# A change to a kernel

A Trainium2 kernel in raw Bass. Each change is traced through the code before it is run; then its result is given, and at the end why.

## The inputs

From the reference program:

~~~python
D_MODEL = 1024
BATCH = 1
SEQ = 256
DEPTH = 1
DEC_BATCH = 8
DEC_SEQ = 1
PAST_LEN = 2048
PAGE_SIZE = 128
MLA_HEADS = 8
Q_LORA = 256
KV_LORA = 128
QK_NOPE = 128
QK_ROPE = 64
V_HEAD = 128
ROPE_THETA = 10000.0
ATTN_SCALE = (QK_NOPE + QK_ROPE) ** -0.5
Q_BLOCK = 128
GLA_HEADS = 4
GLA_DK = 128
GLA_DV = 256
GLA_RANK = 16
GLA_TAU = 16.0
GLA_CHUNK = 64
N_MEM = 256
MEM_HEADS = 4
MEM_HEAD_DIM = 128
N_EXPERTS = 32
TOP_K = 4
D_FF = 1024
SWIGLU_LIMIT = 7.0
SWIGLU_ALPHA = 1.702
EPS = 1e-6
MLA_V_WIDTH = MLA_HEADS * V_HEAD
GLA_K_WIDTH = GLA_HEADS * GLA_DK
GLA_V_WIDTH = GLA_HEADS * GLA_DV
MEM_WIDTH = MEM_HEADS * MEM_HEAD_DIM
IN_SPLITS = (Q_LORA, KV_LORA, QK_ROPE, GLA_K_WIDTH, GLA_K_WIDTH, GLA_V_WIDTH, GLA_V_WIDTH, GLA_RANK, D_MODEL, D_MODEL)
D_IN = Q_LORA + KV_LORA + QK_ROPE + 2 * GLA_K_WIDTH + 2 * GLA_V_WIDTH + GLA_RANK + 2 * D_MODEL
kernel_name = "hybrid_mla_gla_moe_decode_step"
~~~

The reference program's inputs, by name, type and shape:

~~~text
x_prompt: float32 [1, 256, 1024]
x_sample: float32 [8, 1, 1024]
cache_kv_latent: float32 [1, 160, 128, 128]
cache_k_rope: float32 [1, 160, 128, 64]
state_gla: float32 [1, 8, 4, 128, 256]
cache_mem_k: float32 [1, 8, 256, 4, 128]
cache_mem_v: float32 [1, 8, 256, 4, 128]
page_table: int32 [8, 16]
mem_prompt: float32 [1, 256, 1024]
g_attn: float32 [1, 1024]
w_in: float32 [1, 1024, 5584]
g_q: float32 [1, 256]
g_kv: float32 [1, 128]
w_uq: float32 [1, 256, 1536]
w_uk: float32 [1, 128, 8, 128]
w_uv: float32 [1, 128, 8, 128]
w_a2: float32 [1, 16, 512]
b_a: float32 [1, 512]
g_gla: float32 [1, 256]
w_o_mla: float32 [1, 1024, 1024]
w_o_gla: float32 [1, 1024, 1024]
w_out: float32 [1, 1024, 1024]
g_mem: float32 [1, 1024]
w_mk: float32 [1, 1024, 512]
w_mv: float32 [1, 1024, 512]
g_cross: float32 [1, 1024]
w_mq: float32 [1, 1024, 512]
w_mo: float32 [1, 512, 1024]
g_ffn: float32 [1, 1024]
w_router: float32 [1, 1024, 32]
b_router: float32 [1, 32]
w_gate_up: float32 [1, 32, 1024, 2048]
b_gate_up: float32 [1, 32, 2048]
w_down: float32 [1, 32, 1024, 1024]
b_down: float32 [1, 32, 1024]
g_final: float32 [1024]
~~~

## The kernel

This version passes the check below. Parts that the changes do not touch are left out, as marked.

~~~python
from contextlib import ExitStack
import numpy as np
import concourse.bass as bass
from concourse import mybir
ALU = mybir.AluOpType
ACT = mybir.ActivationFunctionType
F32 = mybir.dt.float32
I32 = mybir.dt.int32
U32 = mybir.dt.uint32
AX = mybir.AxisListType.X
P = 128
D = 1024
KC = D // P
PROMPT, SAMPLE = 256, 8
T = PROMPT + SAMPLE
TILES = [(0, 128), (128, 128), (256, 8)]
H_MLA, NOPE, ROPE, LORA = 8, 128, 64, 128
H_GLA, DK, DV, CH = 4, 128, 256, 64
NCH = PROMPT // CH
H_MEM, NMEM = 4, 256
# ... lines 21 to 24 left out
EPS = 1e-6
# ... lines 26 to 31 left out
C_CQ, C_CKV, C_KR, C_GQ, C_GK, C_GV, C_GG, C_GA, C_ZM, C_ZG = 0, 256, 384, 448, 960, 1472, 2496, 3520, 3536, 4560
GAINS = {"g_attn": 0, "g_mem": 8, "g_cross": 16, "g_ffn": 24, "g_final": 32, "g_q": 40, "g_kv": 42, "g_gla": 43, "b_a": 45}
N_GAINS = 49
# ... lines 35 to 41 left out
A_NORMED, A_TABLE = 19840, 19840 + KC * T
# ... lines 43 to 85 left out
LIN = (["cq0", "cq1", "ckv", "kr", "rotk"] + [f"mk{h}" for h in range(4)] + ["mv0", "mv1"]
# ... lines 87 to 90 left out
       + [f"kv{n}" for n in range(8)] + ["gg6", "gg7", "spick"]
       + [f"go{n}" for n in range(4)]
       + [f"zm{c}" for c in range(8)] + [f"zg{c}" for c in range(8)]
       + [f"om{c}" for c in range(8)] + [f"og{c}" for c in range(8)] + [f"wo{c}" for c in range(8)]
# ... lines 95 to 103 stand in the diff
        + [n for u in range(16) for n in TURN_AT_UNIT.get(u, []) + [f"pt{u}"]]
        + ["ko0", "ko1"] + [f"gt{h}" for h in range(4)]
        + [f"xk{b}_{g}" for b in range(8) for g in range(2)] + ["xp0", "xp1", "xst", "xp2", "xp3"]
        + [f"hn{2 * tt + g}" for g in range(2) for tt in range(3)] + ["cwt"])
TI = {n: i for i, n in enumerate(TURN)}
RING = [("in_a", "kr"), ("mk", "mk3"), ("mv", "mv1"), ("uq", "qr7"), ("gv0", "gv3"), ("gq", "gq3"), ("gk", "gk3"), ("gv1", "gv7"),
        ("uv", "uv7"), ("gg0", "gg3"), ("gg1", "gg7"), ("zm0", "zm3"), ("zm1", "zm7"), ("zg0", "zg3"), ("zg1", "zg7"),
        ("om0", "om3"), ("om1", "om7"), ("og0", "og3"), ("og1", "og7"), ("wo0", "wo3"), ("wo1", "wo7"), ("mq", "mq3"), ("mo", "mo7")]
# ... lines 112 to 119 left out
def build(nc, ins, outs, consts, gains):
# ... lines 121 to 125 left out
    with ctx:
        sems = {}
        def S(name):
            if name not in sems:
                sems[name] = ctx.enter_context(nc.semaphore("s_" + name))
            return sems[name]
        def sb(name, n, dt=F32, p=P):
            return ctx.enter_context(nc.sbuf_tensor(name, [p, n], dt))
        B = [ctx.enter_context(nc.psum_tensor(f"bank{i}", [P, 512], F32)) for i in range(8)]
# ... lines 135 to 139 left out
        gT = sb("gains_t", N_GAINS)
        rstd2 = sb("rstd_two", T)[:].rearrange("p (o t) -> p o t", t=T)
        A = sb("arena", ARENA)
        normed = A[:, A_NORMED:A_NORMED + KC * T]
# ... lines 144 to 148 left out
        ident, ones = con("ident"), con("ones")
# ... lines 150 to 154 left out
        def view(o, n, b=None):
            v = A[:, o:o + n]
            return v if b is None else v.rearrange("p (a b) -> p a b", b=b)
# ... lines 158 to 161 left out
        h_T = resid[:].rearrange("p (c t) -> p c t", t=T)
        n_T = normed.rearrange("p (c t) -> p c t", t=T)
# ... lines 164 to 172 left out
        cq, ckvT, krT, rotk = small(2 * T, T), small(T), small(T), small(T)
        rstd = small(T, T)
# ... lines 175 to 192 left out
        def lin_bank(name):
            return B[LI[name] % 4]
# ... lines 195 to 198 left out
        def turn_bank(name):
            return KEY_BANKS[turn_bank_number(TI[name])]
        def turn_sem(name):
            return S("turned_by_dve" if TI[name] % 2 == 0 else "turned_by_act")
        def turned(eng, name):
            eng.wait_ge(turn_sem(name), TI[name] // 2 + 1)
        def lin_done(eng, name):
            eng.wait_ge(S("product_out"), LI[name] + 1)
        def lin_full(eng, name):
            eng.wait_ge(S("product_full"), LI[name] + 1)
# ... lines 209 to 215 stand in the diff
        x_tok = xview(0, 3072, D)
        m_tok = xview(3072, 2048, D)
# ... lines 218 to 223 stand in the diff
        o_past = xview(7728, 256, 128)
        att = [xview(6144 + 256 * i, 256) for i in range(2)]
        attT = [xview(6656 + 256 * i, 256, 128) for i in range(2)]
        nmx = xview(7168, 48)
        UNITS = [(h, qb, (qb + 1) * 128) for h in range(H_MLA) for qb in range(2)]
        gqT, gkT = view(15408, 1056, T), view(15408 + 1056, 1056, T)
        gla, gb = view(2048, 1056, T), view(2048 + 1056, 1056, T)
# ... lines 231 to 247 left out
        Kx = view(11520, 8192).rearrange("p (b t n) -> p b t n", b=8, t=2)
        KxT = [view(10496 + 1024 * b, 1024, NMEM) for b in range(8)]
        Vx = [xview(1024 * b, 1024, 512) for b in range(8)]
# ... lines 251 to 289 left out
        def hn_parts(i):
            tt, g = i // 2, i % 2
            n = TILES[tt][1]
            src = turn_bank(f"hn{i}")[0:n, :].rearrange("t (p k) -> t k p", k=KC)
            parts = [(0, 0, KC)] if tt < 2 else [(0, 0, 4), (32, 4, KC)]
# ... lines 295 to 298 left out
        def _(sp):
            def into(n, nk, cols):
                return slot(n)[:, 0:nk * cols].rearrange("p (c n) -> p c n", c=nk)
            trunk = {"in_a": (w_cols(w_in, 0, 448), 8, 448), "mk": (w_cols(w_mk, 0, 512), 8, 512), "mv": (w_cols(w_mv, 0, 512), 8, 512),
                     "uq": (w_cols(w_uq, 0, 1536), 2, 1536),
                     "uv": (w_uv[0].rearrange("r h v -> r (h v)")[:, None, :], 1, 1024),
                     "gq": (w_cols(w_in, C_GQ, 512), 8, 512), "gk": (w_cols(w_in, C_GK, 512), 8, 512),
                     "mq": (w_cols(w_mq, 0, 512), 8, 512), "mo": (w_cols(w_mo, 0, 1024), 4, 1024)}
            for half in range(2):
                for name, w, at in (("gv", w_in, C_GV), ("gg", w_in, C_GG), ("zm", w_in, C_ZM), ("zg", w_in, C_ZG),
# ... lines 309 to 318 stand in the diff
                elif before_in_slot(n):
                    lin_full(sp, RING[before_in_slot(n)[-1]][1])
# ... lines 321 to 329 stand in the diff
                sp.dma_start(slot(n).rearrange("p (c n) -> p c n", n=rows.shape[-1]), rows).then_inc(S(f"slot{n}_loaded"), 16)
            def gate_up_of(e, j):
                if isinstance(e, int):
                    return w_gate_up[0, e].rearrange("(p c) n -> p c n", p=P)[:, 2 * j:2 * j + 2, :]
# ... lines 334 to 366 left out
            lin_full(sp, last_reader[2])
            load_expert(2, gate_up_of(0, 2))
            lin_full(sp, "xs")
            load_expert(6, gate_up_of(0, 3))
            lin_full(sp, "xpv1")
            load_expert(4, gate_up_of(1, 0))
# ... lines 373 to 379 stand in the diff
            sp.wait_ge(S("turn_full"), TI["hn5"] + 1)
            for h in range(2):
                load_expert(DOWN_SLOT[h], down_of(0, h))
            loads_of_pass(0)
            sp.wait_ge(S("npass"), 1)
            npass = sp.value_load(whole[0:1, 0:1], min_val=1, max_val=MAX_PASS)
            with sp.If(npass > 1):
# ... lines 387 to 391 left out
            sp.wait_ge(S(f"slot{DOWN_SLOT[0]}_used"), npass * N_DOWN)
            r = GAINS["g_final"]
            sp.dma_start(g_rows, gains[r:r + KC, :].rearrange("(o c) p -> o (c p)", o=1).to_broadcast([P, D])).then_inc(S("g_rows"), 16)
            for tt, (t0, n) in enumerate(TILES):
                dst = y_prompt[0, t0:t0 + n, :] if tt < 2 else y_sample[:, 0, :]
                sp.wait_ge(S("y_rows_out"), tt + 1)
                sp.dma_start(dst, y_tok[0:n, tt, :]).then_inc(S("y_stored"), 16)
            sp.wait_ge(S("y_stored"), 48)
        @block.gpsimd
# ... lines 401 to 406 stand in the diff
            pool.dma_start(b_r[:], b_router).then_inc(S("small_loaded"), 16)
            lat_rows = cache_lat[0].rearrange("n (g t) r -> (n g) (t r)", g=16)
            rope_rows = cache_rope[0].rearrange("n (g t) r -> (n g) (t r)", g=16)
# ... lines 410 to 435 left out
            for n in range(4, 16):
                pool.wait_ge(S("turn_full"), TI[f"K{n - 4}_2"] + 1)
                gather_past(n, True)
            for n in range(16):
                if n < 4:
                    pool.wait_ge(S("turn_full"), TI[f"K{n + 12}_2"] + 1)
# ... lines 442 to 455 left out
                store_state(b)
            pool.wait_ge(S("states_done"), 1)
            pool.dma_start(o_state_p[0, 0].rearrange("h k v -> k h v"), states[:, :, NCH - 1, :]).then_inc(S("state_p_out"), 16)
# ... lines 459 to 468 stand in the diff
            for j in range(4):
                pool.dma_start(b_gu[32 * j:32 * j + 32, :], b_gate_up[0, :, 512 * j:512 * j + 512]).then_inc(S("b_gate_up"), 16)
            pool.wait_ge(S("stored"), 16 * 7)
# ... lines 472 to 474 left out
        def _(pe):
            order = [0, 0]
            def open_bank(name):
                assert LIN[order[0]] == name, name
                order[0] += 1
                if LI[name] >= 4:
                    pe.wait_ge(S("product_out"), LI[name] - 3)
            def lin(name, parts, width, m=P):
                open_bank(name)
                for j, (l, r) in enumerate(parts):
                    mm = nc.tensor.matmul(lin_bank(name)[0:m, 0:width], l, r, start=(j == 0), stop=(j == len(parts) - 1))
                mm.then_inc(S("product_full"), 1)
            def turn(name, parts):
                assert TURN[order[1]] == name, name
                order[1] += 1
                i = TI[name]
                if i == KEY_TURNS[2]:
                    lin_done(pe, "own1")
                earlier = [j for j in range(i) if turn_bank_number(j) == turn_bank_number(i)]
                if earlier:
                    pe.wait_ge(turn_sem(name), earlier[-1] // 2 + 1)
                for at, src in parts:
                    k, m = src.shape[0], src.shape[-1]
                    r = src.base_partition()
                    mm = nc.tensor.transpose(turn_bank(name)[0:m, at:at + k], src, ident[r:r + k, r:r + k])
                mm.then_inc(S("turn_full"), 1)
            def norm(k, src, nchunk, width, groups=1):
                pe.wait_ge(S("squares"), squares_before(k) + 1)
                for g in range(groups):
                    for c in range(nchunk):
                        mm = nc.tensor.matmul(B[4 + g][:, 0:width], ones, src[:, (g * nchunk + c) * width:(g * nchunk + c + 1) * width],
                                              start=(c == 0), stop=(c == nchunk - 1))
                mm.then_inc(S("square_sums"), 1)
            def norm_chunk(k, c, width=T):
                pe.wait_ge(S("squares"), squares_before(k) + c + 1)
                mm = nc.tensor.matmul(B[4][:, 0:width], ones, squares[:, c * width:(c + 1) * width], start=(c == 0), stop=(c == KC - 1))
                if c == KC - 1:
# ... lines 512 to 556 stand in the diff
                lin(f"mv{t}", [(memT[:, k, t * P:(t + 1) * P], w("mv", 8, 512)[:, k, :]) for k in range(KC)], 512)
            norm(4, squares, 1, T)
            normed_done(pe, 3)
            w_ready(pe, "uq")
            for h in range(H_MLA):
                lin(f"qn{h}", [(w("uq", 2, 1536)[:, k, 192 * h:192 * h + 128], cq[:, k, :]) for k in range(2)], T)
# ... lines 563 to 580 left out
            for g in range(2):
# ... lines 582 to 587 left out
                mm.then_inc(S("product_full"), 1)
            turned(pe, "ckvt")
            for g in range(2):
# ... lines 591 to 594 left out
                mm.then_inc(S("product_full"), 1)
# ... lines 596 to 620 left out
            def turn_probs(g):
                pe.wait_ge(S("past_exp"), g + 1)
                for c in range(4):
                    turn(f"P{g}_{c}", [(128 * t, past[:, g, 512 * c + 128 * t:512 * c + 128 * t + 128]) for t in range(4)])
            for q in range(4):
                for j in range(4):
                    turn_keys(4 * q + j)
                turned(pe, f"K{4 * q + 3}_1")
                turned(pe, f"K{4 * q + 3}_2")
                for c in range(2):
# ... lines 631 to 636 stand in the diff
            early(1)
            lin_done(pe, "ga")
            for h in range(H_GLA):
                lin(f"la{h}", [(w_a2_sb[:, 128 * h:128 * h + 128], ga)], T)
# ... lines 641 to 673 left out
            def past_values(i):
# ... lines 675 to 684 left out
                mm.then_inc(S("product_full"), 1)
# ... lines 686 to 731 left out
            for tt in range(2):
                name = f"A{tt}"
                open_bank(name)
                for h in range(H_GLA):
                    for odd in range(2):
                        t0 = P * tt + CH * odd
                        mm = nc.tensor.matmul(lin_bank(name)[CH * odd:CH * odd + CH, CH * h:CH * h + CH], gkT[:, h, t0:t0 + CH],
                                              gqT[:, h, t0:t0 + CH], start=True, stop=True)
                mm.then_inc(S("product_full"), 1)
# ... lines 741 to 745 left out
            for h in range(H_GLA):
                for odd in range(2):
                    open_bank(f"kv{2 * h + odd}")
                for tt in range(2):
                    for odd in range(2):
# ... lines 751 to 753 left out
                        if tt == 1:
                            mm.then_inc(S("product_full"), 1)
# ... lines 756 to 761 left out
            mm.then_inc(S("product_full"), 1)
            pe.wait_ge(S("gla_scores"), 1)
            pe.wait_ge(S("states_done"), 1)
            for tt in range(2):
                for pair in range(2):
# ... lines 767 to 780 left out
                    mm.then_inc(S("product_full"), 1)
# ... lines 782 to 790 left out
            turned(pe, "gt2")
            turned(pe, "gt3")
            pe.wait_ge(S("gla_gated"), 2)
            for half in range(2):
                project([f"og{c}" for c in range(4 * half, 4 * half + 4)], f"og{half}", 8, 512, gla_out)
            pe.wait_ge(S("merged"), 8)
            for c in range(KC):
# ... lines 798 to 804 stand in the diff
            w_ready(pe, "mq")
            for h in range(4):
                open_bank(f"mq{h}")
                for k in range(KC):
                    if h == 0:
                        if k == KC - 1:
                            norm_chunk(5, k)
# ... lines 812 to 814 left out
                mm.then_inc(S("product_full"), 1)
# ... lines 816 to 827 left out
            def sample_scores():
# ... lines 829 to 832 left out
                for g in range(2):
                    for h in range(H_MEM):
                        for j in range(4):
                            a = 32 * (16 * g + 4 * j + h)
                            mm = nc.tensor.matmul(lin_bank("xs")[32 * j:32 * j + 32, 0:NMEM], xq_wide[:, a:a + 32], KxT[4 * g + j][:, h, :],
                                                  start=(g + h == 0), stop=(g + h == 4))
                mm.then_inc(S("product_full"), 1)
            def sample_values(g):
                open_bank(f"xpv{g}")
# ... lines 842 to 848 stand in the diff
            lin_done(pe, "mq1")
            memory_scores(0)
            memory_scores(1)
# ... lines 852 to 871 left out
            mm.then_inc(S("product_full"), 1)
# ... lines 873 to 889 left out
            for tt, (t0, n) in enumerate(TILES):
                open_bank(f"lt{tt}")
                nc.tensor.matmul(lin_bank(f"lt{tt}")[0:n, 0:NE + 1], rstd2[0:64, 0, t0:t0 + n], ident[0:64, 0:NE + 1], start=True, stop=False)
                nc.tensor.matmul(lin_bank(f"lt{tt}")[0:n, 0:NE], ones[0:1, 0:n], b_r[:], start=False, stop=True).then_inc(S("product_full"), 1)
# ... lines 894 to 899 left out
                nc.tensor.matmul(out, con("before"), take[:, tt, :], start=(tt == 0), stop=True)
            for tt in range(3):
                mm = nc.tensor.matmul(lin_bank("rk")[:, 3 * NE:4 * NE], ones, take[:, tt, :], start=(tt == 0), stop=(tt == 2))
            mm.then_inc(S("product_full"), 1)
# ... lines 904 to 938 left out
            def down_rows(n, p, e, at=None):
                pe.wait_ge(S("hT"), n + 1)
                pe.wait_ge(S("y_rows"), 2 * n + 4)
                for k in range(KC):
                    h, c = k // 4, k % 4
                    j = DOWN_SLOT[h] if at is None else at[h]
                    if c == 0:
                        pe.wait_ge(S(f"slot{j}_loaded"), 16 * (p * N_DOWN + e + 1 if at is None else (p + 1) * (NE // 2 + 1) + trunk_loads(j)))
# ... lines 947 to 1023 left out
            for c in range(KC):
                pe.wait_ge(S("added"), npass * (8 * NE // 2) + max(c - 1, 0))
                nc.tensor.matmul(B[5 + c % 2][:, 0:T], y_rows[:, 128 * c:128 * c + 128], wselT, start=True, stop=True).then_inc(S("scattered"), 1)
# ... lines 1027 to 1032 left out
        def _(act):
            order = [0]
            steps = [0]
            def link(ins):
                steps[0] += 1
                ins.then_inc(S("act_step"), 1)
                act.wait_ge(S("act_step"), steps[0])
            def out(name, dst, func=ACT.Copy, m=P, width=T, src=None, **kw):
                assert LIN[order[0]] == name, name
                order[0] += 1
                lin_full(act, name)
                nc.scalar.activation(dst, lin_bank(name)[0:m, 0:width] if src is None else src, func, **kw).then_inc(S("product_out"), 1)
            def gain(c, n, name):
                act.wait_ge(S("resid_added"), KC * n + c + 1)
                nc.scalar.activation(n_T[:, c, :], h_T[:, c, :], ACT.Copy, scale=gT[:, GAINS[name] + c:GAINS[name] + c + 1]).then_inc(S("gained"), 1)
            def turn_out(name, parts):
                assert TI[name] % 2 == 1, name
                act.wait_ge(S("turn_full"), TI[name] + 1)
                for dst, m, (a, b) in parts:
                    ins = nc.scalar.copy(dst, turn_bank(name)[0:m, a:b])
                ins.then_inc(S("turned_by_act"), 1)
# ... lines 1054 to 1074 stand in the diff
            for t in range(2):
                out(f"mv{t}", memv[:, t, :], width=512)
            root(4, rstd)
            for h in range(H_MLA):
                out(f"qn{h}", big2[:, h, :])
            for h in range(H_MLA):
                out(f"qr{h}", big3[0:64, h, :], m=ROPE)
# ... lines 1082 to 1103 left out
            def past_exp(g):
                act.wait_ge(S("past_bias"), g + 1)
                nc.scalar.activation(past_own[:, g:g + 1], past_max[:, g, 4:5], ACT.Exp, bias=past_bias[:, g:g + 1], scale=ATTN_SCALE)
                nc.scalar.activation(past[:, g, :], past[:, g, :], ACT.Exp, bias=past_bias[:, g:g + 1], scale=ATTN_SCALE,
                                     accum_out=past_sum[:, g:g + 1]).then_inc(S("past_exp"), 1)
# ... lines 1109 to 1123 left out
            def early(*numbers):
                for n in numbers:
                    if n < len(EARLY):
                        group, c = EARLY[n][:2], int(EARLY[n][2])
                        dst = {"gv": gvT, "gq": gqT, "gk": gkT}[group]
# ... lines 1129 to 1136 left out
            def decay_step(u):
# ... lines 1138 to 1147 left out
                if u == 7:
                    nc.scalar.activation(ge[:, :, PROMPT:T], gla[:, :, PROMPT:T], ACT.Exp, scale=1.0 / 16).then_inc(S("decays"), 1)
# ... lines 1150 to 1152 left out
                if u == 9:
                    nc.scalar.activation(gb[:, :, 0:PROMPT], gb[:, :, 0:PROMPT], ACT.Exp, scale=-1.0 / 16).then_inc(S("k_factors"), 1)
            def rows_of_unit(u):
                for name in TURN_AT_UNIT.get(u, []):
                    if TI[name] % 2:
                        if name == "ks":
                            dst, m = ks_tok, 8
                        else:
                            n = int(name[1])
                            c, g = n // 2, n % 2
                            dst, m = (v_tok[:, c, 512 * g:512 * g + 512], P) if n < 4 else (vs_tok[:, 512 * g:512 * g + 512], 8)
                        turn_out(name, [(dst, m, (0, 512))])
            def unit_exp(u):
                kw = UNITS[u][2]
                act.wait_ge(S("shifted"), u + 1)
                nc.scalar.activation(att[u % 2][:, 0:kw], att[u % 2][:, 0:kw], ACT.Exp, bias=nmx[:, u:u + 1],
                                     accum_out=nmx[:, 16 + u:17 + u]).then_inc(S("exped"), 1)
# ... lines 1170 to 1175 left out
            for u in range(16):
# ... lines 1177 to 1181 left out
                for name in AT_UNIT.get(u, []):
# ... lines 1183 to 1187 left out
                    else:
                        out(name, big2[:, :, PROMPT + 4 * i:PROMPT + 4 * i + 4],
                            src=lin_bank(name)[:, 0:32].rearrange("p (j h) -> p h j", j=4))
# ... lines 1191 to 1195 left out
            nc.scalar.activation(gla_junk[:, 0:DV], SCORE_BANK[:, 0:DV], ACT.Square, accum_out=gla_sum[:, 8:9]).then_inc(S("o_sample_squared"), 1)
# ... lines 1197 to 1203 left out
            nc.scalar.activation(o_smp, SCORE_BANK[:, 0:DV], ACT.Copy, scale=gla_scale[:, 8:9]).then_inc(S("o_sample"), 1)
# ... lines 1205 to 1212 left out
            out("spick", gla_out.rearrange("p (h j) t -> p j h t", j=2)[:, :, :, PROMPT:T],
                src=lin_bank("spick")[:, 0:64].rearrange("p (j h b) -> p j h b", j=2, h=H_GLA))
            for n in range(4):
                tt, pair = n // 2, n % 2
                lin_full(act, f"go{n}")
                for j in range(2):
                    i = 2 * n + j
                    nc.scalar.activation(gla_junk[:, DV * i:DV * i + DV], lin_bank(f"go{n}")[:, DV * j:DV * j + DV], ACT.Square,
                                         accum_out=gla_sum[:, i:i + 1]).then_inc(S("gla_squared"), 1)
# ... lines 1222 to 1224 left out
            for c in range(KC):
                out(f"zm{c}", sig_zm[:, c, :], ACT.Sigmoid)
                if c == 3:
                    for h in range(H_GLA):
                        if TI[f"gt{h}"] % 2:
                            act.wait_ge(S("turn_full"), TI[f"gt{h}"] + 1)
                            for j in range(2):
                                ins = nc.scalar.activation(gla_out[:, 2 * h + j, 0:PROMPT], turn_bank(f"gt{h}")[:, DV * j:DV * j + DV], ACT.Copy,
                                                           scale=gT[:, GAINS["g_gla"] + j:GAINS["g_gla"] + j + 1])
                            ins.then_inc(S("turned_by_act"), 1)
# ... lines 1235 to 1278 left out
            def rows_out(g):
                for tt in range(3):
                    i = 2 * tt + g
                    if TI[f"hn{i}"] % 2:
                        act.wait_ge(S("turn_full"), TI[f"hn{i}"] + 1)
                        for dst, src in hn_parts(i):
                            ins = nc.scalar.copy(dst, src)
                        ins.then_inc(S("turned_by_act"), 1)
# ... lines 1287 to 1302 left out
            def gathered(g):
                act.wait_ge(S("gathered"), g + 1)
                for half in range(2):
                    nc.scalar.copy(xg[:, 4 * half:4 * half + 4, :].rearrange("p a b -> p (a b)"), B[2 + 3 * half][:]).then_inc(S("x_pair"), 1)
            def hidden_out(n):
                act.wait_ge(S("hidden_turned"), n + 1)
                nc.scalar.copy(hT.rearrange("p a b -> p (a b)"), B[3][:]).then_inc(S("hT"), 1)
            def sigmoid(n):
                act.wait_ge(S("gate"), n + 1)
                nc.scalar.activation(sg, gate, ACT.Sigmoid, scale=1.702).then_inc(S("sigmoid"), 1)
# ... lines 1313 to 1320 left out
            def expert_pair(q, p, first):
# ... lines 1322 to 1332 left out
                nc.scalar.copy(wselT, B[6][:, 0:T]).then_inc(S("weights_copied"), 1)
# ... lines 1334 to 1349 left out
            for g in range(2):
                for tt, (_, n) in enumerate(TILES):
                    i = 3 * g + tt
                    act.wait_ge(S("sum_rows"), i + 1)
                    nc.scalar.activation(y_junk[0:n, i, :], Y_BANK[tt][g][0:n, :], ACT.Square, scale=float(D ** -0.5),
                                         accum_out=y_mean[0:n, 2 * tt + g:2 * tt + g + 1]).then_inc(S("sum_squared"), 1)
            for tt, (_, n) in enumerate(TILES):
                act.wait_ge(S("inverse"), 7 + tt)
                nc.scalar.activation(y_mean[0:n, 6 + tt:7 + tt], y_mean[0:n, 6 + tt:7 + tt], ACT.Sqrt).then_inc(S("rstd"), 1)
            assert order[0] == len(LIN)
        @block.vector
        def _(dve):
            V = nc.vector
            steps = [0]
            def link(ins):
                steps[0] += 1
                ins.then_inc(S("dve_step"), 1)
                dve.wait_ge(S("dve_step"), steps[0])
            def turn_out(name, parts):
                assert TI[name] % 2 == 0, name
                dve.wait_ge(S("turn_full"), TI[name] + 1)
                for dst, m, (a, b) in parts:
                    ins = V.tensor_copy(dst, turn_bank(name)[0:m, a:b])
                ins.then_inc(S("turned_by_dve"), 1)
            def square(src, dst):
                V.tensor_tensor(dst, src, src, ALU.mult).then_inc(S("squares"), 1)
# ... lines 1376 to 1382 stand in the diff
                V.reciprocal(rs[:, :, 0:width], rs[:, :, 0:width]).then_inc(S("inverse"), 1)
                dve.wait_ge(S("rstd"), k)
                for c in range(nchunk * groups):
                    r = GAINS[gain] + c % nchunk
                    V.scalar_tensor_tensor(out=dst[:, c, :], in0=src[:, c, :], scalar=gT[:, r:r + 1], in1=rs[:, c // nchunk, 0:width],
                                           op0=ALU.mult, op1=ALU.mult).then_inc(S("normed"), 1)
            def inverse_of_mean(heads):
# ... lines 1390 to 1396 stand in the diff
            def flat(v):
                return v.rearrange("p a b -> p (a b)")
            def bc(v, shape):
                return v.to_broadcast(shape)
            V.memset(krT[64:128, :], 0.0)
# ... lines 1402 to 1425 stand in the diff
            lin_done(dve, "rotk")
            V.tensor_tensor(krT[0:64, :], krT[0:64, :], con("cos", 64), ALU.mult)
            link(V.tensor_tensor(rotk[0:64, :], rotk[0:64, :], con("sin", 64), ALU.mult))
            V.tensor_tensor(krT[0:64, :], krT[0:64, :], rotk[0:64, :], ALU.add).then_inc(S("k_roped"), 1)
            square(ckvT, squares[:, 0:T])
            scale_by_rms(4, ckvT[:, None, :], ckvT[:, None, :], "g_kv", 1, T, LORA, rstd)
            turn_out("mkt0", [(squares[:, 0:512], P, (0, 512))])
# ... lines 1433 to 1436 left out
            V.tensor_tensor(big3[0:64], big3[0:64], big5[0:64], ALU.add).then_inc(S("q_roped"), 1)
# ... lines 1438 to 1454 left out
            def past_offset(g):
# ... lines 1456 to 1458 left out
                V.tensor_scalar(past_bias[:, g:g + 1], past_bias[:, g:g + 1], ATTN_SCALE, None, ALU.mult).then_inc(S("past_bias"), 1)
# ... lines 1460 to 1463 left out
            def past_total(g):
                dve.wait_ge(S("past_exp"), g + 1)
                link(V.tensor_tensor(past_sum[:, g:g + 1], past_sum[:, g:g + 1], past_own[:, g:g + 1], ALU.add))
                V.reciprocal(past_inv[:, g:g + 1], past_sum[:, g:g + 1]).then_inc(S("past_inv"), 1)
            def past_out(g):
# ... lines 1469 to 1473 left out
                V.tensor_scalar(o_past[:, g, :], o_past[:, g, :], past_inv[:, g:g + 1], None, ALU.mult).then_inc(S("o_past"), 1)
# ... lines 1475 to 1489 left out
            def unit_scores(u):
                h, qb, kw = UNITS[u]
                dve.wait_ge(S("scores"), u + 1)
                if u >= 2:
                    dve.wait_ge(S("turn_full"), TI[f"pt{u - 2}"] + 1)
# ... lines 1495 to 1499 left out
            def unit_probs(u):
# ... lines 1501 to 1504 left out
                V.tensor_scalar(s, s, nmx[:, 32 + u:33 + u], None, ALU.mult).then_inc(S("probs"), 1)
# ... lines 1506 to 1509 left out
            def recurrence_step(u):
# ... lines 1511 to 1513 left out
                if u in (4, 5):
                    for h in (2 * u - 8, 2 * u - 7):
                        V.tensor_tensor_scan(gb[:, h, 0:PROMPT], con("carry"), gla[:, h, 0:PROMPT], 0.0, ALU.mult, ALU.add).then_inc(S("cumulated"), 1)
# ... lines 1517 to 1526 left out
                if u == 10:
                    lin_done(dve, "gk3")
                    dve.wait_ge(S("k_factors"), 1)
                    V.tensor_tensor(gtmp[:, :, pr], gtmp[:, :, pr], gkT[:, :, pr], ALU.mult).then_inc(S("gla_kout"), 1)
                if u == 11:
                    V.tensor_tensor(gkT[:, :, pr], gkT[:, :, pr], gb[:, :, pr], ALU.mult).then_inc(S("gla_qk"), 1)
                if u in (12, 13):
                    turned(dve, "ks")
                    for b in range(4 * u - 48, 4 * u - 44):
                        V.tensor_scalar(k_rows[:, b, :], ks_tok, ident[64:72, 64 + b:65 + b], None, ALU.mult).then_inc(S("k_rows"), 1)
# ... lines 1537 to 1539 left out
                for name in TURN_AT_UNIT.get(u, []):
                    if TI[name] % 2 == 0:
                        if name == "ks":
                            dst, m = ks_tok, 8
                        else:
                            n = int(name[1])
                            c, g = n // 2, n % 2
                            dst, m = (v_tok[:, c, 512 * g:512 * g + 512], P) if n < 4 else (vs_tok[:, 512 * g:512 * g + 512], 8)
# ... lines 1548 to 1555 left out
            for b in range(8):
# ... lines 1557 to 1560 left out
                for h in range(4):
                    ins = V.scalar_tensor_tensor(out=st[:, h, :], in0=st[:, h, :], scalar=ge[:, h, t:t + 1],
# ... lines 1563 to 1569 left out
            V.tensor_tensor(AT3, AT3, bc(con("upto")[:, None, :], [P, 8, CH]), ALU.mult).then_inc(S("gla_scores"), 1)
# ... lines 1571 to 1574 left out
            for c in range(1, NCH):
                for h in range(4):
                    ins = V.scalar_tensor_tensor(out=states[:, h, c, :], in0=states[:, h, c - 1, :], scalar=ge[:, h, CH * c + CH - 1:CH * c + CH],
# ... lines 1578 to 1595 left out
            for h in range(H_GLA):
                if TI[f"gt{h}"] % 2 == 0:
                    dve.wait_ge(S("turn_full"), TI[f"gt{h}"] + 1)
                    for j in range(2):
                        ins = V.scalar_tensor_tensor(out=gla_out[:, 2 * h + j, 0:PROMPT], in0=turn_bank(f"gt{h}")[:, DV * j:DV * j + DV],
# ... lines 1601 to 1707 left out
            for tt in range(3):
                ins = V.tensor_tensor(which[:, tt], bc(con("count")[:, None, 0:NE], each[:1] + each[2:]), bc(top_f[:, tt, :, None], each[:1] + each[2:]), ALU.is_equal)
# ... lines 1710 to 1719 left out
            for tt in range(3):
                ins = V.tensor_tensor(which[:, tt], which[:, tt], bc(e4[:, tt, :, None], each[:1] + each[2:]), ALU.mult)
# ... lines 1722 to 1805 left out
            def rows_of_result(tt, n):
                dve.wait_ge(S("rstd"), 7 + tt)
                for g in range(2):
                    a = slice(512 * g, 512 * g + 512)
                    ins = V.scalar_tensor_tensor(out=y_tok[0:n, tt, a], in0=Y_BANK[tt][g][0:n, :], scalar=y_mean[0:n, 6 + tt:7 + tt],
# ... lines 1811 to 1823 left out
def kernel(**inputs):
# ... lines 1825 to 1827 left out
    arrays, ins = {}, []
    for name in [n for n in _INS if n not in GAINS]:
        a = np.ascontiguousarray(inputs[name])
        arrays[f"in_{name}"] = a
        ins.append(nc.dram_tensor(f"in_{name}", a.shape, mybir.dt.from_np(a.dtype), kind="ExternalInput").ap())
    rows = np.concatenate([np.ascontiguousarray(inputs[name]).reshape(-1, P) for name in GAINS])
    arrays["in_gains"] = rows
    gains = nc.dram_tensor("in_gains", rows.shape, F32, kind="ExternalInput").ap()
# ... lines 1836 to 1842 left out
~~~

## The check

Each version is built for the chip and then run in the instruction-level simulator with its race detector on. The run must end, and the outputs must be finite and agree with the reference within bounds. A version can fail by a data race, a semaphore race, a deadlock, NaN or inf, wrong values, a read of memory that it has not written, or a refusal by the build. The simulator fills memory that was never written with NaN and refuses most reads of bytes that still belong to an earlier tile.

## Change 1, to the kernel above

~~~diff
--- before.py
+++ after.py
@@ -95,9 +95,9 @@
        + [f"mq{h}" for h in range(4)] + ["xs", "xh0", "xh1", "xh2", "xpv0", "xpv1", "xh3", "xpick"]
        + [f"mo{c}" for c in range(8)] + ["lg", "lt0", "lt1", "lt2", "rk"])
 LI = {n: i for i, n in enumerate(LIN)}
-NORM_CHUNKS = {1: KC, 2: KC, 3: 2, 4: 1, 5: 0, 6: 0}
-BY_CHUNK = (1, 2, 5, 6)
-TURN = ([f"x{c}" for c in range(8)] + ["gains0", "gains1", "uk0", "uk1"] + [f"m{c}" for c in range(8)]
+NORM_CHUNKS = {1: 1, 2: 0, 3: 2, 4: 1, 5: 0, 6: 0}
+BY_CHUNK = (5, 6)
+TURN = (["gains0", "gains1"] + [f"m{c}" for c in range(8)] + ["uk0", "uk1"]
         + ["mkt0", "mkt1", "ckvt", "krt"]
         + [f"K{n}_{g}" for n in range(12) for g in range(3)] + [f"P0_{c}" for c in range(4)]
         + [f"K{n}_{g}" for n in range(12, 16) for g in range(3)] + [f"P1_{c}" for c in range(4)]
@@ -209,7 +209,7 @@
         def normed_done(eng, k, c=None):
             eng.wait_ge(S("normed"), sum(NORM_CHUNKS[j] for j in range(1, k)) + (NORM_CHUNKS[k] if c is None else c + 1))
         def squares_before(k):
-            return sum(KC if j in BY_CHUNK else 1 for j in range(1, k))
+            return sum(KC if j in BY_CHUNK else 1 for j in range(3, k))
         def w_ready(eng, name):
             n = RI[name]
             eng.wait_ge(S(f"slot{RING_SLOT[n]}_loaded"), 16 * (len(before_in_slot(n)) + 1))
@@ -218,6 +218,9 @@
         memT = xview(5120, 2048, NMEM)
         gain_rows = view(4160 + 512, 128)
         wuk = view(10496, 1024)
+        X_BANK = [B[i] for i in (0, 1, 2, 3, 7, 4, 5, 6)]
+        row_sums = view(14806, 5)
+        square_junk = [view(a, 1024) for a in (8384, 9408, 16432, 17456, 11520)]
         lat = [xview(1024 * i, 1024, 128) for i in range(4)]
         rop = [xview(4096 + 512 * i, 512) for i in range(4)]
         pv = xview(7216, 512, 128)
@@ -309,10 +312,10 @@
                                     ("om", w_o_mla, 0), ("og", w_o_gla, 0), ("wo", w_out, 0)):
                     trunk[f"{name}{half}"] = (w_cols(w, at + 512 * half, 512), 8, 512)
             sp.dma_start(C[:], consts[:, 0:KEPT]).then_inc(S("units_loaded"), 16)
+            sp.dma_start(gain_rows[0:N_GAINS, :], gains).then_inc(S("gains_loaded"), 16)
             for tt, (t0, n) in enumerate(TILES):
                 src = x_prompt[0, t0:t0 + n, :] if tt < 2 else x_sample[:, 0, :]
                 sp.dma_start(x_tok[0:n, tt, :], src).then_inc(S("x_loaded"), 16)
-            sp.dma_start(gain_rows[0:N_GAINS, :], gains).then_inc(S("gains_loaded"), 16)
             for n, (name, _) in enumerate(RING):
                 if name == "zm0":
                     sp.wait_ge(S("kv_sample"), 8)
@@ -321,9 +324,9 @@
                 src, nk, cols = trunk[name]
                 sp.dma_start(into(RING_SLOT[n], nk, cols), src).then_inc(S(f"slot{RING_SLOT[n]}_loaded"), 16)
                 if name == "in_a":
+                    sp.dma_start(m_tok, mem_prompt[0].rearrange("(t p) d -> p t d", p=P)).then_inc(S("mem_loaded"), 16)
                     sp.dma_start(table, consts[:, KEPT:]).then_inc(S("const_loaded"), 16)
                     sp.dma_start(wuk, w_uk[0].rearrange("r h n -> r (h n)")).then_inc(S("uk_loaded"), 16)
-                    sp.dma_start(m_tok, mem_prompt[0].rearrange("(t p) d -> p t d", p=P)).then_inc(S("mem_loaded"), 16)
             def load_expert(n, rows, used=None):
                 if used is not None:
                     sp.wait_ge(S(f"slot{n}_used"), used)
@@ -373,7 +376,7 @@
             load_expert(5, gate_up_of(1, 1))
             lin_full(sp, last_reader[0])
             load_expert(0, gate_up_of(1, 2))
-            sp.wait_ge(S("square_sums"), 6)
+            sp.wait_ge(S("square_sums"), 5)
             sp.wait_ge(S("stored"), 16 * 7)
             load_expert(7, gate_up_of(1, 3))
             lin_full(sp, "lg")
@@ -401,6 +404,7 @@
         def _(pool):
             pool.dma_start(pages[0:16, 0:8].bitcast(I32), page_table.rearrange("b j -> j b"), allow_slow_non_contiguous=True)\
                 .then_inc(S("pages_loaded"), 16)
+            pool.wait_ge(S("x_loaded"), 48)
             pool.dma_start(w_ga.rearrange("p (c n) -> p c n", c=KC), w_cols(w_in, C_GA, 16)).then_inc(S("small_loaded"), 16)
             pool.dma_start(w_a2_sb, w_a2[0]).then_inc(S("small_loaded"), 16)
             pool.dma_start(w_r.rearrange("p (c n) -> p c n", c=KC), w_router[0].rearrange("(c p) n -> p c n", p=P)).then_inc(S("small_loaded"), 16)
@@ -459,10 +463,10 @@
             pool.wait_ge(S("state_p_out"), 16)
             lin_full(pool, "og0")
             for b in range(8):
-                pool.dma_start(Kx[:, b], mem_k_in[0, b].rearrange("(t p) h d -> p t (h d)", p=P)).then_inc(S(f"xkeys{b}"), 16)
-            lin_full(pool, "wo7")
+                pool.dma_start(Kx[:, b], mem_k_in[0, b].rearrange("(t p) h d -> p t (h d)", p=P)).then_inc(S(f"memory{b}"), 16)
+            pool.wait_ge(S("turn_full"), TI["xk7_0"] + 1)
             for b in range(8):
-                pool.dma_start(Vx[b], mem_v_in[0, b].rearrange("(t p) h d -> p t (h d)", p=P)).then_inc(S(f"xvalues{b}"), 16)
+                pool.dma_start(Vx[b], mem_v_in[0, b].rearrange("(t p) h d -> p t (h d)", p=P)).then_inc(S(f"memory{b}"), 16)
             lin_full(pool, "xpv0")
             pool.wait_ge(S("y_rows"), 4)
             pool.dma_start(y_rows[0:32, :], b_down[0]).then_inc(S("b_down"), 16)
@@ -512,45 +516,58 @@
                     mm.then_inc(S("square_sums"), 1)
             def w(name, nk, cols):
                 return slot(RING_SLOT[RI[name]])[:, 0:nk * cols].rearrange("p (c n) -> p c n", c=nk)
-            def project(names, ring_name, nk, cols, rhs, width=T, m=P, first=0, norm_of_rhs=None):
+            def project(names, ring_name, nk, cols, rhs, width=T, m=P, first=0):
                 w_ready(pe, ring_name)
                 for j, name in enumerate(names):
                     a = first + m * j
                     open_bank(name)
                     for k in range(nk):
-                        if norm_of_rhs is not None and j == 0:
-                            normed_done(pe, norm_of_rhs, k)
                         mm = nc.tensor.matmul(lin_bank(name)[0:m, 0:width], w(ring_name, nk, cols)[:, k, a:a + m], rhs[:, k, 0:width],
                                               start=(k == 0), stop=(k == nk - 1))
                     mm.then_inc(S("product_full"), 1)
             pe.wait_ge(S("units_loaded"), 16)
-            pe.wait_ge(S("x_loaded"), 48)
-            for c in range(KC):
-                turn(f"x{c}", [(t0, x_tok[0:n, tt, c * P:(c + 1) * P]) for tt, (t0, n) in enumerate(TILES)])
-                if c >= 3:
-                    norm_chunk(1, c - 3)
             pe.wait_ge(S("gains_loaded"), 16)
             turn("gains0", [(0, gain_rows[0:32, :])])
             turn("gains1", [(0, gain_rows[32:N_GAINS, :])])
-            for c in range(5, KC):
-                norm_chunk(1, c)
+            pe.wait_ge(S("x_loaded"), 48)
+            for c in range(KC):
+                if c >= 6:
+                    turned(pe, f"gains{c - 6}")
+                for tt, (t0, n) in enumerate(TILES):
+                    mm = nc.tensor.transpose(X_BANK[c][:, t0:t0 + n], x_tok[0:n, tt, c * P:(c + 1) * P], ident[0:n, 0:n])
+                mm.then_inc(S("x_turned"), 1)
+            def input_product(name, a, m):
+                pe.wait_ge(S("x_copied"), LI[name] + 1)
+                open_bank(name)
+                for k in range(KC):
+                    if name == "cq0":
+                        pe.wait_ge(S("x_gained"), k + 1)
+                    mm = nc.tensor.matmul(lin_bank(name)[0:m, 0:T], w("in_a", 8, 448)[:, k, a:a + m], n_T[:, k, :], start=(k == 0), stop=(k == KC - 1))
+                mm.then_inc(S("product_full"), 1)
+            w_ready(pe, "in_a")
+            input_product("cq0", 0, P)
+            input_product("cq1", P, P)
+            input_product("ckv", C_CKV, P)
+            pe.wait_ge(S("x_copied"), KC)
+            pe.wait_ge(S("rstd"), 1)
+            for tt, (t0, n) in enumerate(TILES):
+                mm = nc.tensor.matmul(B[4][:, t0:t0 + n], row_sums[0:n, tt:tt + 1].to_broadcast([n, P]), ident[0:n, 0:n], start=True, stop=True)
+            mm.then_inc(S("square_sums"), 1)
+            input_product("kr", C_KR, ROPE)
+            pe.wait_ge(S("mem_scaled"), 1)
+            for c in range(KC):
+                turn(f"m{c}", [(128 * t, m_tok[:, t, c * P:(c + 1) * P]) for t in range(2)])
             pe.wait_ge(S("pages"), 1)
             pe.wait_ge(S("const_loaded"), 16)
             nc.tensor.matmul(SCORE_BANK[:, 0:8], con("spread", 16), pages[0:16, 8:16], start=True, stop=True).then_inc(S("page_rows"), 1)
             pe.wait_ge(S("uk_loaded"), 16)
             for g in range(2):
                 turn(f"uk{g}", [(128 * j, wuk[:, (4 * g + j) * 128:(4 * g + j + 1) * 128]) for j in range(4)])
-            pe.wait_ge(S("mem_loaded"), 16)
-            for c in range(KC):
-                turn(f"m{c}", [(128 * t, m_tok[:, t, c * P:(c + 1) * P]) for t in range(2)])
-            project(["cq0", "cq1"], "in_a", 8, 448, n_T, norm_of_rhs=1)
-            for c in range(KC):
-                norm_chunk(2, c, NMEM)
-            project(["ckv"], "in_a", 8, 448, n_T, first=256)
-            lin("kr", [(w("in_a", 8, 448)[:, k, C_KR:C_KR + ROPE], n_T[:, k, :]) for k in range(KC)], T, ROPE)
             lin_done(pe, "kr")
             lin("rotk", [(con("rot", 64), krT[0:64, :])], T, ROPE)
-            project([f"mk{h}" for h in range(4)], "mk", 8, 512, memT, NMEM, norm_of_rhs=2)
+            turned(pe, "m6")
+            turned(pe, "m7")
+            project([f"mk{h}" for h in range(4)], "mk", 8, 512, memT, NMEM)
             norm(3, squares, 2, T)
             w_ready(pe, "mv")
             for t in range(2):
@@ -631,6 +648,7 @@
                     past_scores(2 * q, c)
                 if q == 2:
                     turn_probs(0)
+            normed_done(pe, 1)
             early(0)
             pe.wait_ge(S("small_loaded"), 64)
             lin("ga", [(w_ga[:, 16 * k:16 * k + 16], n_T[:, k, :]) for k in range(KC)], T, 16)
@@ -798,7 +816,7 @@
                 project([f"wo{c}"], f"wo{c // 4}", 8, 512, mla_out, first=128 * (c % 4))
                 if c >= 2:
                     norm_chunk(5, c - 2)
-                pe.wait_ge(S(f"xkeys{c}"), 16)
+                pe.wait_ge(S(f"memory{c}"), 16)
                 for g in range(2):
                     turn(f"xk{c}_{g}", [(NMEM * i + P * t, Kx[:, c, t, P * (2 * g + i):P * (2 * g + i) + P]) for i in range(2) for t in range(2)])
             norm_chunk(5, 6)
@@ -842,7 +860,7 @@
                 for t in range(2):
                     for j in range(4):
                         if t == 0:
-                            pe.wait_ge(S(f"xvalues{4 * g + j}"), 16)
+                            pe.wait_ge(S(f"memory{4 * g + j}"), 32)
                         mm = nc.tensor.matmul(lin_bank(f"xpv{g}")[32 * j:32 * j + 32, :], xsT[:, t, 32 * j:32 * j + 32],
                                               Vx[4 * g + j][:, t, :], start=(t == 0), stop=(t == 1))
                 mm.then_inc(S("product_full"), 1)
@@ -1054,21 +1072,35 @@
             def root(k, dst):
                 act.wait_ge(S("inverse"), k)
                 nc.scalar.activation(dst, dst, ACT.Sqrt).then_inc(S("rstd"), 1)
+            turn_out("gains1", [(gT[:, 32:N_GAINS], P, (0, N_GAINS - 32))])
+            turned(act, "gains0")
+            for c in range(KC):
+                act.wait_ge(S("x_turned"), c + 1)
+                nc.scalar.activation(n_T[:, c, :], X_BANK[c][:, 0:T], ACT.Copy, scale=gT[:, GAINS["g_attn"] + c:GAINS["g_attn"] + c + 1])\
+                    .then_inc(S("x_gained"), 1)
+            def square_rows(i, src, n):
+                nc.scalar.activation(square_junk[i][0:n, :], src, ACT.Square, scale=float(D ** -0.5), accum_out=row_sums[0:n, i:i + 1])\
+                    .then_inc(S("token_sums"), 1)
+            def root_of_rows(k, parts):
+                act.wait_ge(S("inverse"), k)
+                for cols, n in parts:
+                    ins = nc.scalar.activation(row_sums[0:n, cols], row_sums[0:n, cols], ACT.Sqrt)
+                ins.then_inc(S("rstd"), 1)
+            act.wait_ge(S("x_loaded"), 48)
+            for tt, (_, n) in enumerate(TILES):
+                square_rows(tt, x_tok[0:n, tt, :], n)
+            root_of_rows(1, [(slice(0, 2), P), (slice(2, 3), SAMPLE)])
+            act.wait_ge(S("mem_loaded"), 16)
+            for t in range(2):
+                square_rows(3 + t, m_tok[:, t, :], P)
+            root_of_rows(2, [(slice(3, 5), P)])
             for c in range(1, KC, 2):
-                turn_out(f"x{c}", [(h_T[:, c, :], P, (0, T))])
-            turn_out("gains1", [(gT[:, 32:N_GAINS], P, (0, N_GAINS - 32))])
-            act.wait_ge(S("square_sums"), 1)
+                act.wait_ge(S("turn_full"), TI[f"m{c}"] + 1)
+                nc.scalar.activation(memT[:, c, :], turn_bank(f"m{c}")[:, 0:NMEM], ACT.Copy, scale=gT[:, GAINS["g_mem"] + c:GAINS["g_mem"] + c + 1])\
+                    .then_inc(S("turned_by_act"), 1)
             turn_out("uk1", [(ukT[:, 512:1024], P, (0, 512))])
-            root(1, rstd)
-            for c in range(1, KC, 2):
-                turn_out(f"m{c}", [(memT[:, c, :], P, (0, NMEM))])
-            for c in range(2):
-                out(f"cq{c}", cq[:, c, :])
-            out("ckv", ckvT)
-            act.wait_ge(S("rope_cleared"), 1)
-            out("kr", krT[0:64, :], m=ROPE)
+            order[0] += 4
             out("rotk", rotk[0:64, :], m=ROPE)
-            root(2, rstd[:, :, 0:NMEM])
             for h in range(4):
                 out(f"mk{h}", memk[:, h, :], width=NMEM)
             root(3, rstd)
@@ -1376,7 +1408,7 @@
             def square_chunk(src, c, width):
                 V.tensor_tensor(squares[:, c * width:(c + 1) * width], src, src, ALU.mult).then_inc(S("squares"), 1)
             def scale_by_rms(k, src, dst, gain, nchunk, width, dim, rs, groups=1):
-                dve.wait_ge(S("square_sums"), k)
+                dve.wait_ge(S("square_sums"), k - 1)
                 for g in range(groups):
                     ins = V.tensor_scalar(rs[:, g, 0:width], B[4 + g][:, 0:width], 1.0 / dim, EPS, ALU.mult, ALU.add)
                 link(ins)
@@ -1390,7 +1422,7 @@
                 link(V.tensor_scalar(gla_scale[:, heads], gla_sum[:, heads], 1.0 / DV, EPS, ALU.mult, ALU.add))
                 V.reciprocal(gla_scale[:, heads], gla_scale[:, heads]).then_inc(S("gla_inverse"), 1)
             def inverse_of_squares(k, dim, rs):
-                dve.wait_ge(S("square_sums"), k)
+                dve.wait_ge(S("square_sums"), k - 1)
                 link(V.tensor_scalar(rs, B[4][:, 0:T], 1.0 / dim, EPS, ALU.mult, ALU.add))
                 V.reciprocal(rs, rs).then_inc(S("inverse"), 1)
                 dve.wait_ge(S("rstd"), k)
@@ -1402,24 +1434,42 @@
             V.memset(big3[64:128, :, :], 0.0).then_inc(S("rope_cleared"), 1)
             dve.wait_ge(S("pages_loaded"), 16)
             V.tensor_copy(pages[0:16, 8:16], pages[0:16, 0:8].bitcast(I32)).then_inc(S("pages"), 1)
+            turn_out("gains0", [(gT[:, 0:32], P, (0, 32))])
             for c in range(KC):
-                if c % 2 == 0:
-                    turn_out(f"x{c}", [(h_T[:, c, :], P, (0, T))])
-                turned(dve, f"x{c}")
-                square_chunk(h_T[:, c, :], c, T)
-            turn_out("gains0", [(gT[:, 0:32], P, (0, 32))])
+                dve.wait_ge(S("x_gained"), c + 1)
+                V.tensor_copy(h_T[:, c, :], X_BANK[c][:, 0:T]).then_inc(S("x_copied"), 1)
+            def inverse_of_rows_at_start(tiles, parts):
+                dve.wait_ge(S("token_sums"), tiles)
+                for cols, n in parts:
+                    ins = V.tensor_scalar(row_sums[0:n, cols], row_sums[0:n, cols], EPS, None, ALU.add)
+                link(ins)
+                for cols, n in parts:
+                    ins = V.reciprocal(row_sums[0:n, cols], row_sums[0:n, cols])
+                ins.then_inc(S("inverse"), 1)
+            def input_out(name, dst, m=P):
+                lin_full(dve, name)
+                V.tensor_tensor(dst, lin_bank(name)[0:m, 0:T], rstd2[0:m, 0, :], ALU.mult).then_inc(S("product_out"), 1)
+            inverse_of_rows_at_start(3, [(slice(0, 2), P), (slice(2, 3), SAMPLE)])
+            dve.wait_ge(S("square_sums"), 1)
+            link(V.tensor_copy(rstd2[:, 0, :], B[4][:, 0:T]))
+            input_out("cq0", cq[:, 0, :])
+            input_out("cq1", cq[:, 1, :])
+            input_out("ckv", ckvT)
+            inverse_of_rows_at_start(5, [(slice(3, 5), P)])
+            dve.wait_ge(S("rstd"), 2)
+            for t in range(2):
+                ins = V.tensor_scalar(m_tok[:, t, :], m_tok[:, t, :], row_sums[:, 3 + t:4 + t], None, ALU.mult)
+            ins.then_inc(S("mem_scaled"), 1)
+            input_out("kr", krT[0:64, :], ROPE)
+            for c in range(0, KC, 2):
+                dve.wait_ge(S("turn_full"), TI[f"m{c}"] + 1)
+                V.tensor_scalar(memT[:, c, :], turn_bank(f"m{c}")[:, 0:NMEM], gT[:, GAINS["g_mem"] + c:GAINS["g_mem"] + c + 1], None, ALU.mult)\
+                    .then_inc(S("turned_by_dve"), 1)
             dve.wait_ge(S("page_rows"), 1)
             for i in range(2):
                 V.tensor_scalar(idx[:, i, :], SCORE_BANK[:, 0:8], con("within")[:, i:i + 1], 2.0, ALU.add, ALU.mult).then_inc(S("idx"), 1)
             turn_out("uk0", [(ukT[:, 0:512], P, (0, 512))])
-            turned(dve, "gains1")
-            scale_by_rms(1, h_T, n_T, "g_attn", KC, T, D, rstd)
-            for c in range(KC):
-                if c % 2 == 0:
-                    turn_out(f"m{c}", [(memT[:, c, :], P, (0, NMEM))])
-                turned(dve, f"m{c}")
-                square_chunk(memT[:, c, :], c, NMEM)
-            scale_by_rms(2, memT, memT, "g_mem", KC, NMEM, D, rstd)
+            V.tensor_tensor(n_T, n_T, bc(rstd2, [P, KC, T]), ALU.mult).then_inc(S("normed"), 1)
             lin_done(dve, "cq1")
             square(flat(cq), squares[:, 0:2 * T])
             scale_by_rms(3, cq, cq, "g_q", 2, T, 256, rstd)
~~~

### Trace

1. Hunks in order.
- `NORM_CHUNKS`, `BY_CHUNK`, `TURN`: the counts for `normed` and `squares` change, the eight `x` turns go, and `m*` comes before `uk*`.
- `squares_before` now sums from 3.
- New `X_BANK`, `row_sums` (arena 14806, 5 columns) and five `square_junk` views.
- SP: `gains` loads before x, `m_tok` before `table`; `square_sums` wait 6 becomes 5.
- Pool: waits `x_loaded` 48 before the small loads; `xkeys`/`xvalues` become `memory{b}`, and the Vx loads wait on `xk7_0`.
- PE: x transposes into eight banks, `input_product`, a row-sum broadcast into B4, m turns after `mem_scaled`, `normed_done(pe, 1)` before `early(0)`, waits of 16 and 32 on `memory`.
- ACT: gain copies, row squares, roots, `memT` odd chunks, `order[0] += 4`.
- DVE: `k - 1` on `square_sums`, copies to `h_T`, `input_out` for four products, m scaling, n_T scaled in place.

2. Turn numbering. gains0=0, gains1=1, m0..m7=2..9, uk0=10, uk1=11, mkt0=12. Eight names left, so every later parity is as before. PE issues gains, m, uk in that order, so the assert on `TURN[order[1]]` holds. ACT takes gains1 and odd m, then uk1; DVE takes gains0, even m, uk0. `turned(pe, "m6")` needs 8//2+1 = 5 on the DVE semaphore: gains0, m0, m2, m4, m6 give 5. `turned(pe, "m7")` needs 5 from ACT: gains1, m1, m3, m5, m7. These match.

3. X banks. c=0..7 go to B0, B1, B2, B3, B7, B4, B5, B6. Could the transposes for c=6, 7 hit the banks that still hold gains0 and gains1? They wait on both turn-outs. `turn_bank_number` and `KEY_BANKS` are left out; the placement of B5 and B6 last fits those waits, but no printed line names the banks. On the reading side, ACT reads bank c and increments `x_gained`; DVE waits for c+1 before its copy, so the two never share a bank: ACT is then on the next one.

4. Reuse of the X banks. cq0, cq1, ckv, kr have LI 0..3 and banks B0..B3, and wait `x_copied` 1, 2, 3, 4. The copy follows the gain read, so both readers are finished. B4 (c=5) is rewritten after `x_copied` 8. The m turns and the `SCORE_BANK` product follow `mem_scaled`, which DVE raises after all eight copies. Each bank is freed before it is written.

5. Is there a wait cycle at the start? PE: gains, x transposes (needing gains0/1 out), cq0, cq1, ckv, then `rstd` 1. ACT: gains1, gains0 wait, eight gains, three row squares (`token_sums` 3), `inverse` 1, root. DVE: memsets, pages, gains0, eight copies, `token_sums` 3, `inverse` 1, then `square_sums` 1. PE's first three products need only gains and copies, not `product_out`, so PE reaches `rstd` 1, broadcasts, and raises `square_sums` 1. DVE then drains cq0, cq1, ckv. ACT meanwhile takes m rows (`token_sums` 5), DVE raises `inverse` 2, ACT `rstd` 2, DVE `mem_scaled`. PE has issued kr before that wait, so DVE's kr drain does not block. m turns follow; DVE and ACT drain alternately; `page_rows` comes after m7 on PE and after m6 on DVE; uk last. The chain ends.

6. Counters. `square_sums`: row sums 1, norm 3 gives 2, norm 4 gives 3, then 4 and 5; DVE waits `k - 1`, and SP waits 5. `inverse` and `rstd`: 1 and 2 from rows, then 3, 4, 5, 6, so `act.wait_ge(S("inverse"), 7 + tt)` keeps its meaning. `squares`: cq 1, ckv 2; `squares_before(3)` = 0, (4) = 1, (5) = 2, (6) = 10. `normed`: n_T 1, cq to 3, ckv to 4; `normed_done(pe, 3)` = 1+0+2 = 3, in agreement.

7. At the start `product_out` now has two incrementers. DVE raises 1..4, ACT starts with rotk at 5. Can ACT's arrive before DVE's fourth? rotk's matmul follows `lin_done(pe, "kr")` = 4, and ACT waits for rotk's `product_full`. A wait for 1..4 can be met by DVE alone, so there is no semaphore race.

8. Arithmetic. Square with scale D^-0.5 accumulates the mean of squares; plus EPS, reciprocal, Sqrt gives the per-token factor. In the B4 product K=n, M=128, lhsT is the factor broadcast along columns, rhs is ident: out[m, j] = factor[j]. Column 2 is used in rows 0..7 only at all of its writers and readers, so no unwritten row is read. The three `start=True` products share B4 on disjoint columns: the Trainium skill's PSUM page says first_mm clears bits, not data, so nothing is lost. n_T carries x times gain; the four products are scaled by column afterwards, which commutes with the contraction.

9. In-place n_T multiply. Does PE still read n_T? kr is its last early reader, and DVE waited for kr's `product_full` in `input_out`. Later readers, `early(0)` and ga, sit behind `normed_done(pe, 1)`. `rstd2` is linked after its copy. `input_out` takes one PSUM and one SBUF input, which the PSUM page's limit of one PSUM tensor input allows on VectorE.

10. Same-engine reads on DVE. The VectorE page warns that back-to-back read-after-write needs a semaphore. row_sums is linked between add and reciprocal; gT from gains0 is read after `x_gained` waits that ACT raised only after `turned(act, "gains0")`. gT 32..48 from ACT: PE waits gains1 before x7, and x_gained 8 follows that, which covers the dropped `turned(dve, "gains1")`. cq is read after `lin_done(dve, "cq1")`, krT after rotk is done. The removed `rope_cleared` wait stood before ACT's krT write, which is now on DVE; the memset clears krT[64:128] and the write is krT[0:64], so the two share no rows; `k_roped` comes later still.

11. m_tok. ACT squares it after `mem_loaded`; DVE overwrites it after `token_sums` 5 and `rstd` 2; PE turns it after `mem_scaled`. The gathers into `lat` reuse those columns; their waits are left out in part, but `idx` now follows `page_rows`, which follows m7 on PE.

12. `memory{b}`. Could a Vx increment fill the wait for 16? Pool waits for xk7_0, and PE passed all eight waits of 16 before that turn, so no Vx DMA is in flight then. Values wait for 32, the full count of both. PE issues wo7 before xk7_0, so the older `lin_full(pool, "wo7")` condition is still implied.

13. Scratch. The five junk views are disjoint from one another, from wuk (10496..11519), gain_rows (4672..4799), row_sums and n_T (from 19840). Overlap with `small`, big buffers or `squares` cannot be settled, since those offsets are left out. The `squares` writes come after `token_sums` 5 anyway.

14. Weighing. No printed line yields a fault. The riskiest new access is the in-place n_T scaling against PE's input products, closed by `lin_full(dve, name)` for kr. What remains open is the unseen arena layout and the turn-bank numbers. The forecast is that the version will pass.

Verdict before the run: it passes the check (chance of passing: 82 in 100).

### Result

The version passed the check.

## Why change 1 passed

A near version failed with a data race:

~~~text
PsumBankConflict: PSUM bank conflict (core 0): Activation READ(bank0) and the earlier DVE READ(bank0) both use PSUM bank 0, partitions 0-31, and nothing orders them: the earlier instruction is DVE instruction #5 and engine Activation is only synchronized with DVE instructions through #4.
Prior Instruction I-5790 : DVE TensorCopy wait:S[s_x_turned]>=1 out=[dt.float32@resid_set:[[2112, 128], [1, 264]]] in=[dt.float32@bank0_set:[[512, 128], [1, 264]]]  update:S[s_x_copied]++1
[cut]
~~~

From that version to this one:

~~~diff
--- before.py
+++ after.py
@@ -465,5 +465,5 @@
             for b in range(8):
                 pool.dma_start(Kx[:, b], mem_k_in[0, b].rearrange("(t p) h d -> p t (h d)", p=P)).then_inc(S(f"memory{b}"), 16)
-            lin_full(pool, "wo7")
+            pool.wait_ge(S("turn_full"), TI["xk7_0"] + 1)
             for b in range(8):
                 pool.dma_start(Vx[b], mem_v_in[0, b].rearrange("(t p) h d -> p t (h d)", p=P)).then_inc(S(f"memory{b}"), 16)
@@ -1437,5 +1437,5 @@
             turn_out("gains0", [(gT[:, 0:32], P, (0, 32))])
             for c in range(KC):
-                dve.wait_ge(S("x_turned"), c + 1)
+                dve.wait_ge(S("x_gained"), c + 1)
                 V.tensor_copy(h_T[:, c, :], X_BANK[c][:, 0:T]).then_inc(S("x_copied"), 1)
             def inverse_of_rows_at_start(tiles, parts):
~~~

The place where it could most easily have broken is the pair of readers of each `X_BANK[c]`. ACT reads the bank for the scaled copy into `n_T`, and DVE reads the same bank for the plain copy into `h_T`. Neither writes the bank, but the Trainium skill's PSUM page counts a ScalarE read against a VectorE read of one bank and quadrant as a collision.

What keeps it right is `dve.wait_ge(S("x_gained"), c + 1)`. ACT's activation raises `x_gained` when it completes, so DVE opens bank c only after ACT has finished reading it.

The near version had `dve.wait_ge(S("x_turned"), c + 1)` there. ACT waits on the same `x_turned` count, so one PE increment released both engines onto one bank. The message names that pair for c = 0: `Activation READ(bank0)` against the DVE `TensorCopy` with `wait:S[s_x_turned]>=1`, writing `resid_set`, with nothing ordering them. The other differing line, the Pool wait before the `Vx` loads, touches no PSUM bank and is not named by the message; step 12 covers what it closes.

The deciding rule comes from the message and agrees with the skill page. By that page the near version could harm a chip run, wherever the two reads coincide (not run).

The trace in hindsight. Step 3 decided it: DVE waits for `x_gained`, "so the two never share a bank". That is the ordering the near version lacked.

Step 5 has one false phrase: the first three products "need only gains and copies". They also stand behind `w_ready(pe, "in_a")`, a DMA wait. SP issues that load without waiting on these products, so the no-cycle finding stands.

Step 14 ranks the in-place `n_T` product as riskiest; the near run shows the shared bank reads were the fragile place.

Steps 3, 11 and 13 left turn-bank numbers, gather waits and arena offsets open, because those lines are left out. The simulator pass settles them for the simulated run only.

To carry over. When a change lets ScalarE and VectorE both read the same PSUM bank after one TensorE write, check that one engine waits on the other's completion and not only on TensorE's: two reads of one bank and quadrant also collide.
